# A change to a kernel

A Trainium2 kernel in raw Bass. Each change is traced through the code before it is run; then its result is given, and at the end why.

## The inputs

From the reference program:

~~~python
D_MODEL = 1024
BATCH = 1
SEQ = 1024
DEPTH = 1
DEC_BATCH = 8
DEC_SEQ = 16
PAST_LEN = 512
CHUNK = 64
LEFT_CHUNKS = 8
ATT_WINDOW = LEFT_CHUNKS * CHUNK
BAND = (LEFT_CHUNKS + 1) * CHUNK
N_HEADS = 8
HEAD_DIM = 64
D_ATT = N_HEADS * HEAD_DIM
MAX_REL = 128
D_CONV = D_MODEL // 2
CONV_W = 3
N_GROUPS = 4
EXPERTS_PER_GROUP = 8
N_EXPERTS = N_GROUPS * EXPERTS_PER_GROUP
TOP_K = 2
D_EXPERT = 512
MOE_BLOCK = 128
EPS = 1e-6
IN_SIZES = [D_ATT, D_ATT, D_ATT, D_CONV, D_CONV, D_CONV, D_MODEL, D_MODEL]
IN_COLS = sum(IN_SIZES)
IN_SPLITS = [int(i) for i in np.cumsum(IN_SIZES)[:-1]]
kernel_name = 'chunk_stream_hybrid_step'
_drawn_inputs = setup_inputs
def setup_inputs(seed: int = 0) -> dict:
    key = jax.random.key(seed)
    ks = jax.random.split(key, 27)
    nrm = lambda k, shape, s: jax.random.normal(k, shape, jnp.float32) * s
    kv_rows = min(ATT_WINDOW, PAST_LEN)
    return {
        'x_prompt': nrm(ks[0], (BATCH, SEQ, D_MODEL), 1.0),
        'x_sample': nrm(ks[1], (DEC_BATCH, DEC_SEQ, D_MODEL), 1.0),
        'cache_attn_k': nrm(ks[2], (DEPTH, DEC_BATCH, kv_rows, N_HEADS, HEAD_DIM), 1.0),
        'cache_attn_v': nrm(ks[3], (DEPTH, DEC_BATCH, kv_rows, N_HEADS, HEAD_DIM), 1.0),
        'state_conv': nrm(ks[4], (DEPTH, DEC_BATCH, CONV_W - 1, D_CONV), 1.0),
        'c_prompt': nrm(ks[5], (BATCH, D_MODEL), 1.0),
        'c_sample': nrm(ks[6], (DEC_BATCH, D_MODEL), 1.0),
        'w_ada': nrm(ks[7], (DEPTH, D_MODEL, 6 * D_MODEL), 0.5 * D_MODEL ** -0.5),
        'b_ada': nrm(ks[8], (DEPTH, 6 * D_MODEL), 0.02),
        'norm1_g': 1.0 + nrm(ks[9], (DEPTH, D_MODEL), 0.02),
        'norm2_g': 1.0 + nrm(ks[10], (DEPTH, D_MODEL), 0.02),
        'w_in': nrm(ks[11], (DEPTH, D_MODEL, IN_COLS), D_MODEL ** -0.5),
        'rel_bias': nrm(ks[12], (DEPTH, N_HEADS, 2 * MAX_REL + 1), 0.5),
        'conv_w': nrm(ks[13], (DEPTH, CONV_W, D_CONV), CONV_W ** -0.5),
        'conv_b': nrm(ks[14], (DEPTH, D_CONV), 0.02),
        'w_pa': nrm(ks[15], (DEPTH, D_ATT, D_MODEL), D_ATT ** -0.5),
        'w_pb': nrm(ks[16], (DEPTH, D_CONV, D_MODEL), D_CONV ** -0.5),
        'w_o': nrm(ks[17], (DEPTH, D_MODEL, D_MODEL), D_MODEL ** -0.5),
        'w_group': nrm(ks[18], (DEPTH, D_MODEL, N_GROUPS), D_MODEL ** -0.5),
        'b_group': nrm(ks[19], (DEPTH, N_GROUPS), 0.01),
        'w_expert': nrm(ks[20], (DEPTH, D_MODEL, N_EXPERTS), D_MODEL ** -0.5),
        'b_expert': nrm(ks[21], (DEPTH, N_EXPERTS), 0.01),
        'w_e_gate': nrm(ks[22], (DEPTH, N_EXPERTS, D_MODEL, D_EXPERT), D_MODEL ** -0.5),
        'w_e_up': nrm(ks[23], (DEPTH, N_EXPERTS, D_MODEL, D_EXPERT), D_MODEL ** -0.5),
        'w_e_down': nrm(ks[24], (DEPTH, N_EXPERTS, D_EXPERT, D_MODEL), D_EXPERT ** -0.5),
        'final_g': 1.0 + nrm(ks[25], (D_MODEL,), 0.02),
    }
def setup_inputs(seed=0):
    import zlib
    import numpy as np
    out = dict(_drawn_inputs(seed))
    spreads = {}
    factors = {'cache_attn_k': 4.921,
     'cache_attn_v': 3.829,
     'norm2_g': 5.11,
     'rel_bias': 5.226,
     'conv_b': 8.0,
     'b_group': 8.0,
     'b_expert': 8.0,
     'final_g': 2.786}
    for name, (base, spread) in spreads.items():
        noise = np.random.default_rng([zlib.crc32(name.encode()), seed]).standard_normal(out[name].shape)
        drawn = base * np.exp(spread * noise) if base else spread * noise
        out[name] = __import__('jax').numpy.asarray(drawn.astype(out[name].dtype))
    for name, factor in factors.items():
        out[name] = (out[name] * factor).astype(out[name].dtype)
    return out
~~~

## The kernel

This version passes the check below. Parts that the changes do not touch are left out, as marked.

~~~python
from contextlib import ExitStack
import concourse.bass as bass
from concourse import mybir
ALU = mybir.AluOpType
ACT = mybir.ActivationFunctionType
AX = mybir.AxisListType
F32 = mybir.dt.float32
F32R = mybir.dt.float32r
I32 = mybir.dt.int32
P = 128
D = 1024
KT = D // P
NP_TOK, SEQS, DEC = 1024, 8, 16
NS_TOK = SEQS * DEC
T = NP_TOK + NS_TOK
NPT = NP_TOK // P
NT = T // P
H, HD = 8, 64
# ... lines 19 to 22 left out
MAXREL = 128
NREL = 2 * MAXREL + 1
# ... lines 25 to 34 left out
SEQROW = SEQS
# ... lines 36 to 44 left out
def wait(eng, sem, value):
    if isinstance(value, int) and value <= 0:
        return
    eng.wait_ge(sem, value)
# ... lines 49 to 56 left out
def build(nc, x_prompt, x_sample, cache_attn_k, cache_attn_v, state_conv, c_prompt, c_sample,
# ... lines 58 to 61 left out
    with ExitStack() as ctx:
        base = (nc.sbuf_base + 63) // 64 * 64
        KB = 1024
        CONST, RING, ARENA = 0, 8 * KB + 512, 56 * KB + 512
        def at(name, shape, offset, dt=F32):
            return nc.alloc_sbuf_tensor_at(name, shape, dt, offset=base + int(offset))
# ... lines 68 to 71 left out
        def dram(name, shape, dt=F32):
            return nc.dram_tensor(name, shape, dt).ap()
        mod_d = dram("mod_d", (SEQS + 1, 6 * D))
# ... lines 75 to 79 left out
        def small(name, shape, dt=F32):
# ... lines 81 to 88 left out
        ident = small("ident", [P, P])
        before = small("before", [P, P])
# ... lines 91 to 93 left out
        sumsq = small("sumsq", [P, 4, NT])
# ... lines 95 to 117 left out
        def A(kb):
            return ARENA + kb * KB
        def X(kb):
            return RING + 8 * 4 * KB + kb * KB
        aring = [at(f"aring{j}", [P, KT, 512], RING + j * SLOT if j < 3 else A(108)) for j in range(4)]
        hTh = at("hTh", [P, KT, T], A(0), F32R)
        hTl = at("hTl", [P, KT, T], A(36), F32R)
        qT = at("qT", [P, HP, T], A(72))
        kT = at("kT", [P, HP, NP_TOK], A(90))
        kTs = at("kTs", [P, HP, NS_TOK], A(106))
# ... lines 128 to 141 stand in the diff
        g1 = at("g1", [P, D], A(104))
        bias = at("bias", [P, H, BAND], A(128))
        qz = at("qz", [P, 2, 2, P], A(148))
        S = at("S", [P, 2, BAND], X(0))
# ... lines 146 to 148 left out
        NK = PAST + DEC
# ... lines 150 to 174 left out
        x1 = at("x1", [P, NT, D], A(48))
# ... lines 176 to 184 left out
        def rt(i, shape, dt=F32):
# ... lines 186 to 220 left out
        fg = at("fg", [P, D], A(132))
        ya = at("ya", [P, NT, D], RING)
# ... lines 223 to 228 stand in the diff
            if sample:
                return Us[:, m, :, 2:], src.rearrange("p (q t) -> p q t", t=DEC)
# ... lines 231 to 238 stand in the diff
            prev_in conv_last conv_out newc_sb cu_done
            g_ready g_sig g_done wr_in
            mods2 xr_in0 xr_in1 o_done x1_done n2_sq n2_rt n2_h n2_tr n2_evac n2_log n2_lev h2_out0 h2_out1
            picks ranks rconst onehot table_ps route_done routed gathers zrow_ok y_zeroed
# ... lines 243 to 249 stand in the diff
        w_in2 = w_in[0].rearrange("(k p) n -> p k n", p=P)
        w_ada2 = w_ada[0].rearrange("(k p) n -> p k n", p=P)
# ... lines 252 to 256 left out
        NADA = 6 * D // 512
        ada_units = [cols(w_ada2, c, 512) for c in range(NADA)]
# ... lines 259 to 263 left out
        for f in range(KT):
            units.append(cols(w_in2, 24 + f, P))
            units.append(cols(w_in2, 32 + f, P))
            units.append([w_pa2[:, :, f * P:(f + 1) * P], w_pb2[:, :, f * P:(f + 1) * P]])
# ... lines 268 to 274 stand in the diff
            return 32 * (u // NSLOT + 1) + (ADA_IN if u % NSLOT < 4 else 0)
        def unit_in(u):
            return landed[u % NSLOT], landed_value(u)
        LAST_IN = [landed_value(max(u for u in range(NU) if u % NSLOT == j)) for j in range(NSLOT)]
        block = ctx.enter_context(nc.Block())
        def load_mod(eng, dst, part, signal):
            eng.dma_start(dst[:, 0, :], bass.AP(mod_d.tensor, SEQROW * 6 * D + part * D, [[0, P], [1, D]])
                          ).then_inc(signal, 16)
            for q in range(SEQS):
                eng.dma_start(dst[q * DEC:(q + 1) * DEC, 1, :],
                              bass.AP(mod_d.tensor, q * 6 * D + part * D, [[0, DEC], [1, D]])
                              ).then_inc(signal, 16)
        def vec_all(eng, dst, vec, n, signal):
            eng.dma_start(dst, bass.AP(vec.tensor, vec.offset, [[0, P], [1, n]])).then_inc(signal, 16)
        @block.sync
        def _(sp):
# ... lines 291 to 294 left out
            def load_caches():
                sp.wait_ge(s["v_out"], 32)
                sp.wait_ge(s["s_attc"], HP * NPT)
                old_keys(0)
                for q in range(SEQS):
                    if q + 1 < SEQS:
# ... lines 301 to 303 left out
                                 ).then_inc(s[f"v_in{q % 2}"], 16)
                    sp.dma_start(v16[:, q % 2, :], new_v_sample[0, q].rearrange("t h d -> t (h d)")
# ... lines 306 to 319 stand in the diff
                if u == NU - 2:
                    sp.wait_ge(s["g_ready"], 4 * 24)
                    for j in range(2):
                        sp.wait_ge(landed[j], landed_value(u - NSLOT + j))
                if u < NSLOT:
                    sp.wait_ge(s["unit_used"], min(9 + u, NADA))
                elif u < NU - 2:
                    sp.wait_ge(s["unit_used"], NADA + u - NSLOT + 1)
                for i, src in enumerate(halves):
                    sp.dma_start(ring_f[:, slot_of(u), 1, 4 * i:4 * i + 4, :], src
                                 ).then_inc(landed[u % NSLOT], 16)
            def mixture(t):
                wait(sp, s["o_done"], t - 1)
                sp.dma_start(mixr[:, t % 2], mix_d[t]).then_inc(s[f"mix_in{t % 2}"], 16)
# ... lines 334 to 341 stand in the diff
            load_mod(sp, shift2, 3, s["mods2"])
# ... lines 343 to 354 left out
            def load_gate_up(e):
                for j in range(4):
                    wait(sp, s["gu_used"], e * 4 + (j - 3))
                    sp.dma_start(place_of(j), half_of(j, e)).then_inc(landed[j], 16)
            def load_down(e):
                for j in range(4, 6):
                    wait(sp, s["d_used"], e * 2 + (j - 5))
                    sp.dma_start(place_of(j), half_of(j, e)).then_inc(landed[j], 16)
            sp.wait_ge(s["unit_used"], NADA + NU)
# ... lines 364 to 382 left out
            for t in range(NT):
                sp.wait_ge(s["f_done"], t + 1)
                dst = y_prompt[0, t * P:(t + 1) * P, :] if t < NPT else y_sample.rearrange("s t d -> (s t) d")
                sp.dma_start(dst, yo[:, t % 2, :]).then_inc(s[f"f_out{t % 2}"], 16)
            sp.wait_ge(s["f_out0"], 16 * 5)
            sp.wait_ge(s["f_out1"], 16 * 4)
# ... lines 389 to 392 left out
        def _(pool):
# ... lines 394 to 407 stand in the diff
            link(nc.gpsimd.memset(ones[:], 1.0))
            link(nc.gpsimd.memset(eps[:], EPS))
            nc.gpsimd.iota(tokid[:], [[P, NT]], base=0, channel_multiplier=1,
                           allow_small_or_imprecise_dtypes=True).then_inc(s["consts"], 1)
            pool.dma_start(relin[:], rel_bias[0]).then_inc(s["rel_in"], 16)
            with nc.allow_non_contiguous_dma("conv taps, channel-major"):
                for j in range(CW):
                    pool.dma_start(convw[:, j, :], conv_w[0, j].rearrange("(m p) -> p m", p=P)
                                   ).then_inc(s["conv_in"], 16)
                pool.dma_start(convw[:, CW, :], conv_b[0].rearrange("(m p) -> p m", p=P)
                               ).then_inc(s["conv_in"], 16)
                pool.dma_start(wr[:, :, 0:G], w_group[0].rearrange("(k p) g -> p k g", p=P)
                               ).then_inc(s["wr_in"], 16)
                pool.dma_start(wr[:, :, G:NLOG], w_expert[0].rearrange("(k p) g -> p k g", p=P)
# ... lines 422 to 433 stand in the diff
            pool.wait_ge(s["rel_out"], 16)
# ... lines 435 to 442 stand in the diff
            for h in range(6):
# ... lines 444 to 447 left out
            with pool.Fori(E, NBLK) as b:
                for j in range(D // 256):
                    pool.dma_start(y_rows[:, bass.ds(b, 1), j, :].rearrange("p b c -> p (b c)"), zrow[:]
# ... lines 451 to 474 left out
            pool.wait_ge(s["s_attc"], HP * NPT)
            pool.wait_ge(s["s_ptc"], H * NPT)
# ... lines 477 to 480 left out
            pool.wait_ge(s["ks_at"], H * SEQS)
# ... lines 482 to 492 left out
            for t in range(NT):
                wait(pool, s["x1_done"], t - 1)
                src = x_prompt[0, t * P:(t + 1) * P, :] if t < NPT else x_sample.rearrange("s t d -> (s t) d")
                pool.dma_start(xr[:, t % 2, :], src).then_inc(s[f"xr_in{t % 2}"], 16)
# ... lines 497 to 534 left out
            with pool.If(n_ov > 0):
                with pool.Fori(0, OVF) as o:
                    with pool.If(o < n_ov):
                        nc.gpsimd.tensor_copy(idx[:, 0:1], table[:, bass.ds(o + E, 1)]).then_inc(s["o_idx"], 1)
                        pool.wait_ge(s["o_idx"], o + 1)
                        pool.sem_inc(s["gathers"], 1)
                        pool.indirect_dma_start(out=xg[:, 0, :], out_offset=None, in_=h2_d,
                                                in_offset=bass.IndirectOffsetOnAxis(ap=idx[:, 0:1], axis=0)
# ... lines 543 to 547 left out
            for t in range(NT):
                wait(pool, s[f"ya_in{t % 4}"], 32 * (t // 4))
                for k, buf in enumerate((ya, yb)):
# ... lines 551 to 573 stand in the diff
                                     bias=eps[:, 0:1]).then_inc(s["n1_rt"], 1)
            square_root(0)
            for t in range(NT):
                if t + 1 < NT:
                    square_root(t + 1)
                act.wait_ge(s["n1_tr"], t + 1)
# ... lines 580 to 587 stand in the diff
                    act.wait_ge(*unit_in(u))
                    sl = slot_of(u)
                    nc.scalar.copy(ring_r[:, sl, 0], ring_f[:, sl, 1]).then_inc(s["w_hi"], 1)
# ... lines 591 to 598 stand in the diff
                    for c0, cn in TOKCH:
                        if c0 == 0:
                            weights_high_to(4 * what + m + 3)
                        act.wait_ge(s["gemm"], g + 1)
                        src = ps[:, 4 + g % 4, 0:cn]
                        if what == 0:
                            nc.scalar.mul(qT[:, m, c0:c0 + cn], src, HD ** -0.5).then_inc(s["gev_qk"], 1)
                        else:
                            for t0, tn, sample in parts(c0, cn):
                                dst = kTs[:, m, t0 - NP_TOK:t0 - NP_TOK + tn] if sample else kT[:, m, t0:t0 + tn]
                                nc.scalar.copy(dst, src[:, t0 - c0:t0 - c0 + tn]).then_inc(s["gev_qk"], 1)
                        g += 1
            weights_high_to(UV + 4)
            for i in range(5):
# ... lines 613 to 615 left out
                nc.scalar.copy(kk[:, i % 2, :], ps[:, 4 + g % 4, :]).then_inc(s["gev_kout"], 1)
                g += 1
            for t in range(NT):
                act.wait_ge(s["gemm"], g + 1)
                nc.scalar.copy(v[:, t, :], ps[:, 4 + g % 4, :]).then_inc(s["gev_v"], 1)
                g += 1
            NA = H * NPT
            def exp_rows(a):
                act.wait_ge(s["s_sb"], a + 1)
                wait(act, s["s_pt"], a - 1)
                c0 = P * (4 - min(a // 2 % NPT, 4))
# ... lines 627 to 643 left out
            def old_keys_half(q):
                act.wait_ge(s["k_tr"], q + 1)
                wait(act, s["ks_sc"], q)
                nc.scalar.copy(kcT[:, 0:2, :], bank(0, 2).rearrange("p (m c) -> p m c", m=2)
                               ).then_inc(s["k_trc"], 1)
            old_keys_half(0)
            for q in range(SEQS):
                act.wait_ge(s["ks_sb"], q + 1)
# ... lines 652 to 664 stand in the diff
                for c0, cn in TOKCH:
                    act.wait_ge(s["gemm"], g + 1)
                    for t0, tn, sample in parts(c0, cn):
                        nc.scalar.copy(*u_part(m, c0, t0, tn, sample, g)).then_inc(s["gev_conv"], 1)
# ... lines 669 to 675 left out
            nc.scalar.copy(atth[:], qT[:]).then_inc(s["b_hi"], 1)
            for m in range(HP):
# ... lines 678 to 680 left out
                nc.scalar.copy(Yh[:, m, :], Y[:, m, :]).then_inc(s["b_hi"], 1)
# ... lines 682 to 694 left out
            def mixture_high(t):
                act.wait_ge(s[f"mix_in{t % 2}"], 16 * (t // 2 + 1))
                nc.scalar.copy(mixh[:, t % 2], mixr[:, t % 2]).then_inc(s["w_hi"], 1)
            mixture_high(0)
            mixture_high(1)
            for t in range(NT):
# ... lines 701 to 710 left out
                nc.scalar.copy(h2T[:], bank(4, 2)).then_inc(s["n2_evac"], 1)
# ... lines 712 to 715 left out
            def weights_high(e, js):
                for j in js:
                    act.wait_ge(landed[j], LAST_IN[j] + (e + 1) * 16)
                    nc.scalar.copy(mhi[j][:], mraw[j][:]).then_inc(s["gu_hi" if j < 4 else "d_hi"], 1)
            def rows_high(e, r):
                act.wait_ge(s["xg_tr"], e + 1)
                wait(act, s["gu_used"], e * 4 - 4)
                nc.scalar.copy(xTh[:, r, :], bank(0, 2)).then_inc(s["xTh_ok"], 1)
            def silu(e):
                act.wait_ge(s["gu_used"], e * 4 + 2)
                wait(act, s["h_ok"], e)
                nc.scalar.activation(sg[:], bank(2), ACT.Silu).then_inc(s["silu_ok"], 1)
            def hidden_high(e):
                act.wait_ge(s["h_tr"], e + 1)
                wait(act, s["d_used"], e * 2)
                nc.scalar.copy(hhTh[:], bank(4)).then_inc(s["hTh_ok"], 1)
            def result(e, r, stored=None):
                act.wait_ge(s["d_used"], e * 2 + 2)
                wait(act, s[f"y_out{r}"], stored)
                nc.scalar.copy(yy[:, r, :], bank(5, 2)).then_inc(s["y_ok"], 1)
# ... lines 736 to 767 left out
            with act.If(n_ov > 0):
                with act.Fori(0, OVF) as o:
                    with act.If(o < n_ov):
                        act.wait_ge(s["o_w"], (o + 1) * 96)
                        for j in range(6):
                            nc.scalar.copy(mhi[j][:], mraw[j][:]).then_inc(s["o_act"], 1)
                        act.wait_ge(s["o_pe"], o * 4 + 1)
                        nc.scalar.copy(xTh[:, 0, :], bank(0, 2)).then_inc(s["o_act"], 1)
                        act.wait_ge(s["o_pe"], o * 4 + 2)
                        nc.scalar.activation(sg[:], bank(2), ACT.Silu).then_inc(s["o_act"], 1)
                        act.wait_ge(s["o_pe"], o * 4 + 4)
                        nc.scalar.copy(hhTh[:], bank(4)).then_inc(s["o_act"], 1)
                        act.wait_ge(s["o_dve"], o * 10 + 10)
                        dst = y_d.rearrange("(p b) d -> p b d", b=NBLK)[:, bass.ds(o + E, 1), :]
                        act.dma_start(dst.rearrange("p b d -> p (b d)"), yy[:, 0, :]).then_inc(s["o_out"], 16)
            def weigh(t):
# ... lines 784 to 800 stand in the diff
            V = nc.vector
# ... lines 802 to 813 stand in the diff
            dve.wait_ge(s["rel_in"], 16)
            link(V.memset(relrow[:, 0:4 * P], 0.0))
            V.tensor_scalar(relrow[:, 0:4 * P], relrow[:, 0:4 * P], relin[:, NREL - 1:NREL], None,
# ... lines 817 to 826 stand in the diff
                                hTh[:, :, t * P:(t + 1) * P].bitcast(F32), ALU.subtract).then_inc(s["n1_lo"], 1)
            for t in range(NT):
# ... lines 829 to 841 stand in the diff
            def split_rest(out, value, high, sig):
                V.tensor_tensor(out, value, high.bitcast(F32), ALU.subtract).then_inc(sig, 1)
# ... lines 844 to 851 left out
            dve.wait_ge(s["bias_in"], 16 * H)
# ... lines 853 to 856 left out
            def masked(a):
                i, h = a // 2 % NPT, 2 * (a // 2 // NPT) + a % 2
                c0 = P * (4 - min(i, 4))
# ... lines 860 to 893 left out
            dve.wait_ge(s["sb_in"], 16 * H)
            def queries(q):
                wait(dve, s["ks_sc"], q - 1)
                qv = qblk[:, q % 2, :].rearrange("p (a b) -> p a b", b=160)
                V.tensor_copy(qv[0:HD, 0:HP, 0:DEC], qT[0:HD, :, NP_TOK + q * DEC:NP_TOK + (q + 1) * DEC]).then_inc(s["qb"], 1)
# ... lines 899 to 914 left out
            for q in range(SEQS):
# ... lines 916 to 919 left out
                link(V.tensor_tensor_reduce(out=Ss[:], in0=bank(4, 2)[:, 0:NK], in1=sbias[:], scale=1.0,
                                            scalar=-3e38, op0=ALU.add, op1=ALU.max,
                                            accum_out=rowmax[:, 64 + q:65 + q]))
# ... lines 923 to 927 left out
                V.reciprocal(rinv[:, 64 + q:65 + q], rowsum[:, 64 + q:65 + q]).then_inc(s["link_dve"], 1)
# ... lines 929 to 943 left out
            for m in range(HP):
                weights_rest_to(UCV + m + 3)
                for n, (c0, cn) in enumerate(TOKCH):
                    dve.wait_ge(s["gemm"], g + 1)
                    for t0, tn, sample in parts(c0, cn):
                        dve.wait_ge(s["gev_conv"], 4 * m + n + 1 + sample)
                        dst, src = u_part(m, c0, t0, tn, sample, g)
                        V.tensor_tensor(dst, dst, src, ALU.mult).then_inc(s["cu_done"], 1)
# ... lines 952 to 961 left out
            dve.wait_ge(s["conv_in"], 16 * (CW + 1))
# ... lines 963 to 992 left out
            for i in range(24):
# ... lines 994 to 1006 left out
                V.tensor_tensor(mixc[:, 0:cn], sgA[:, 0:cn], sgB[:, 0:cn], ALU.add).then_inc(s["g_done"], 1)
# ... lines 1008 to 1017 left out
            def residual(t):
                r, side = t % 2, int(t == NPT)
# ... lines 1020 to 1022 left out
                V.tensor_tensor(x1[:, t, :], x1[:, t, :], xr[:, r, :], ALU.add).then_inc(s["x1_done"], 1)
            def log_bias(t):
                dve.wait_ge(s["n2_log"], t + 1)
                V.tensor_tensor(logits[:, t, :], ps[:, 6, 0:NLOG], br[:], ALU.add).then_inc(s["n2_lev"], 1)
            dve.wait_ge(s["wr_in"], 64)
            residual(0)
            for t in range(NT):
                r, side = t % 2, int(t == NPT)
# ... lines 1031 to 1036 left out
                link(V.scalar_tensor_tensor(out=h2[:, r, :], in0=x1[:, t, :], scalar=sumsq[:, 1, t:t + 1],
                                            in1=scale2[:, side, :], op0=ALU.mult, op1=ALU.mult))
                V.tensor_tensor(h2[:, r, :], h2[:, r, :], shift2[:, side, :], ALU.add).then_inc(s["n2_h"], 1)
                if t + 2 < NT:
                    mixture_rest(t + 2)
                if t + 1 < NT:
                    residual(t + 1)
# ... lines 1044 to 1049 stand in the diff
                return row.unsqueeze(1).to_broadcast([P, NT, n])
            def first_max(out, src, mx, n, buf, m2):
                link(V.tensor_reduce(mx, src, AX.X, ALU.max))
                link(V.tensor_tensor(buf, src, b3(mx, n), ALU.is_equal))
                link(V.tensor_tensor(buf, buf, c3(tieb[:, 0:n], n), ALU.mult))
# ... lines 1055 to 1077 left out
            V.tensor_tensor(picked[:], o1[:], o2[:], ALU.add).then_inc(s["ranks"], 1)
# ... lines 1079 to 1112 left out
            for k in range(2):
# ... lines 1114 to 1121 left out
                V.tensor_tensor(oneblk[:, ch, 0:NBLK], oneblk[:, ch, 0:NBLK].bitcast(F32), b3(tokid[:], NBLK),
                                ALU.mult).then_inc(s["onehot"], 1)
# ... lines 1124 to 1146 left out
            def hidden(e):
# ... lines 1148 to 1150 left out
                V.tensor_tensor(hh[:], sg[:], bank(3), ALU.mult).then_inc(s["h_ok"], 1)
# ... lines 1152 to 1177 left out
            with dve.If(n_ov > 0):
                with dve.Fori(0, OVF) as o:
                    with dve.If(o < n_ov):
# ... lines 1181 to 1187 left out
                        V.tensor_tensor(hh[:], sg[:], bank(3), ALU.mult).then_inc(s["o_dve"], 1)
# ... lines 1189 to 1191 left out
                        V.tensor_copy(yy[:, 0, :], bank(5, 2)).then_inc(s["o_dve"], 1)
            dve.wait_ge(s["mods3"], 16 * 10)
            def combine(t):
                side = int(t == NPT)
                dve.wait_ge(s[f"ya_in{t % 4}"], 32 * (t // 4 + 1))
                dve.wait_ge(s["f_w"], t + 1)
                link(V.scalar_tensor_tensor(out=ya[:, t, :], in0=yb[:, t, :], scalar=wts[:, 1, t:t + 1],
                                            in1=ya[:, t, :], op0=ALU.mult, op1=ALU.add))
                link(V.tensor_tensor(ya[:, t, :], ya[:, t, :], gate2[:, side, :], ALU.mult))
                wait(dve, s["f_sq"], 2 * t)
# ... lines 1202 to 1216 stand in the diff
            pe.wait_ge(s["consts"], 1)
            pe.wait_ge(s["c_silu"], 1)
            n = SEQS + 1
            for k in range(KT):
                last = tr(ps[:, 6, k * n:(k + 1) * n], c_sb[:, k * P:(k + 1) * P], ident[0:n, 0:n])
# ... lines 1222 to 1239 stand in the diff
                    last = tr(bank(2 * r, 2)[:, k * P:(k + 1) * P], ht[:, r, k * P:(k + 1) * P], ident[:])
                last.then_inc(s["n1_tr"], 1)
            pe.wait_ge(s["n1_lo"], NT)
            pe.wait_ge(s["mod_sb"], NADA)
# ... lines 1244 to 1255 left out
            def release(u):
                pe.wait_ge(s["gemm"], used[1])
                if u + 1 > used[0]:
                    pe.sem_inc(s["unit_used"], u + 1 - used[0])
# ... lines 1260 to 1278 left out
            for i in range(5):
                b = group("gev_kout", i + 1)
                for m in range(HP):
                    src = kT[:, m, (4 + i) * P:(5 + i) * P] if i < 4 else kTs[:, m, :]
# ... lines 1283 to 1332 left out
            def att_t(pair):
                pe.wait_ge(s["s_at"], pair + 1)
                wait(pe, s["s_attc"], pair)
                tr(ps[:, 7, 0:P], attt[:, pair % 2, :], ident[:]).then_inc(s["s_att"], 1)
# ... lines 1337 to 1348 left out
            pe.wait_ge(s["s_attc"], HP * NPT)
# ... lines 1350 to 1370 left out
            for q in range(SEQS):
# ... lines 1372 to 1376 left out
                wait(pe, s["ks_at"], H * q)
                for c in range(4):
                    tr(ps[:, 6, c * P:(c + 1) * P], Ps[:, c * P:(c + 1) * P], ident[:])
                tr(ps[0:DEC, 5, P:2 * P], Ps[:, PAST:NK], ident[:]).then_inc(s["ks_pt"], 1)
# ... lines 1381 to 1385 left out
                mm(ps[:, 7, :], PTs[0:DEC, 4, :], v16[:, r, :], start=False, stop=True).then_inc(s["ks_pv"], 1)
# ... lines 1387 to 1392 left out
            pe.wait_ge(s["ks_at"], H * SEQS)
# ... lines 1394 to 1407 left out
            for i in range(24):
# ... lines 1409 to 1414 left out
                for kind, (sl, un, k0, kn, xh, xl, br) in enumerate((
# ... lines 1416 to 1427 left out
                    if i % 3 == 0 and f > 0 and kind == 0:
                        pe.wait_ge(s["g_ready"], 4 * i)
                        pe.sem_inc(s["unit_used"], 3)
            pe.wait_ge(s["g_ready"], 4 * 24)
            pe.sem_inc(s["unit_used"], 3)
# ... lines 1433 to 1444 left out
            for t in range(NT):
# ... lines 1446 to 1449 left out
                for k in range(KT):
                    last = tr(bank(4, 2)[:, k * P:(k + 1) * P], h2[:, t % 2, k * P:(k + 1) * P], ident[:])
# ... lines 1452 to 1454 left out
                for k in range(KT):
                    last = mm(ps[:, 6, 0:NLOG], h2T[:, k * P:(k + 1) * P], wr[:, k, :],
                              start=(k == 0), stop=(k == KT - 1))
                last.then_inc(s["n2_log"], 1)
# ... lines 1459 to 1464 stand in the diff
            mm(ps[:, 1, 0:NT * E], ones[:], pv, start=True, stop=True).then_inc(s["ranks"], 1)
            for j in range(2 * NT):
                if j % NT == 0:
                    pe.wait_ge(s["onehot"], 2 * (j // NT) + 2)
                last = mm(ps[:, 2, 0:NBP], onerow[:, j, :], oneblk[:, j, :], start=(j == 0), stop=(j == 2 * NT - 1))
# ... lines 1470 to 1577 left out
    for i, shape in enumerate(_OUTS):
# ... lines 1579 to 1582 left out
~~~

## The check

Each version is built for the chip and then run in the instruction-level simulator with its race detector on. The run must end, and the outputs must be finite and agree with the reference within bounds. A version can fail by a data race, a semaphore race, a deadlock, NaN or inf, wrong values, a read of memory that it has not written, or a refusal by the build. The simulator fills memory that was never written with NaN and refuses most reads of bytes that still belong to an earlier tile. The race detector takes semaphore waits and drains, with what follows from them, as order. Queue order serves between TensorE's matmuls and transposes, except in the row-tile case below; on another engine it does not order a compute instruction's write after an earlier compute instruction's read, whatever the distance. It also counts as data races, when nothing orders them, two engines on one PSUM bank and 32-partition quadrant, reads included; two matmuls from different row tiles of one tiling mode into one bank and quadrant; and two Pool instructions in which different Q7 cores both read or both write the same 16 partitions, the cores being counted from each operand's start partition. A wait on an engine's compute instruction covers its earlier compute instructions. Most reads of SBUF or PSUM bytes last written under another tensor's name are refused, padding included.

## Change 1, to the kernel above

~~~diff
--- before.py
+++ after.py
@@ -128,14 +128,14 @@
         v = at("v", [P, NT, DA], A(108))
         kk = at("kk", [P, 2, DA], A(144))
         zrow = at("zrow", [P, 256], A(149))
-        bada0 = at("bada0", [SEQS + 1, 4 * 512], A(60))
         relin = at("relin", [H, NREL], A(148.5))
         relrow = at("relrow", [H, P - 1 + BAND], A(124))
         c_sb = at("c_sb", [SEQS + 1, D], A(124))
         cT = at("cT", [P, KT, SEQS + 1], A(128))
-        modc = at("modc", [SEQS + 1, 2, 512], A(128.5))
-        bada1 = at("bada1", [SEQS + 1, 8 * 512], A(132.5))
-        xt = at("xt", [P, 2, D], A(72))
+        modc = at("modc", [SEQS + 1, 3, 512], A(128.5))
+        bada = at("bada", [SEQS + 1, 3, 512], A(134.5))
+        spread = at("spread", [SEQS + 1, 2, P], A(149.5))
+        xts = [at(f"xt{j}", [P, D], A(72 + 4 * j) if j < 2 else A(140.5 + 4 * (j - 2))) for j in range(4)]
         ht = at("ht", [P, 2, D], A(80))
         scale1 = at("scale1", [P, 2, D], A(88))
         shift1 = at("shift1", [P, 2, D], A(96))
@@ -223,6 +223,7 @@
         yb = at("yb", [P, NT, D], RING + 36 * KB)
         yo = at("yo", [P, 2, D], RING + 72 * KB)
         yq = at("yq", [P, D], RING + 80 * KB)
+        ys = at("ys", [P, 2, D], RING + 84 * KB)
         ps = psum("ps", [P, 8, 512])
         def u_part(m, c0, t0, tn, sample, g):
             src = ps[:, 4 + g % 4, t0 - c0:t0 - c0 + tn]
@@ -231,8 +232,8 @@
             return U[:, m, 2 + t0:2 + t0 + tn], src
         def bank(b, n=1):
             return ps[:, b:b + n, :].rearrange("p b c -> p (b c)")
-        names = """consts conv_in c_in badain c_silu cT_ps cT_sb unit_used mod_sb mod_out0 mod_out1 rel_in rel_sb rel_out
-            mods1 x_in0 x_in1 n1_sq n1_rt n1_h n1_tr n1_evac
+        names = """consts conv_in c_in c_silu cT_ps cT_sb unit_used mod_sb mod_out0 mod_out1 mod_out2 bc_ps bc_sb rel_in rel_sb rel_out
+            mods1 x_in0 x_in1 x_in2 x_in3 n1_sq n1_rt n1_h n1_tr n1_evac
             gemm gev_qk gev_kout gev_v gev_prev gev_conv qz_ok kk_out v_out bias_in bias_ok
             s_scores s_sb s_p s_pt s_ptc s_pv s_at s_att s_attc
             k_in0 k_in1 v_in0 v_in1 sb_in w_hi w_lo n1_lo b_hi b_lo mix_out mix_in0 mix_in1 k_tr k_trc qb ks_sc ks_sb ks_p ks_ev ks_pt ks_ptc ks_pv ks_att ks_at
@@ -243,7 +244,7 @@
             xg_in0 xg_in1 idxc xg_tr xTh_ok xTl_ok gu_hi gu_lo d_hi d_lo gu_used d_used
             silu_ok h_ok h_tr hTh_ok hTl_ok y_ok y_out0 y_out1
             o_w o_idx o_xg o_pe o_act o_dve o_dn o_out
-            mods3 ya_in0 ya_in1 ya_in2 ya_in3 f_w f_sq f_rt f_out0 f_out1 f_done
+            mods3 ya_in0 ya_in1 ya_in2 ya_in3 f_w f_sq f_rt f_ri f_sc f_out0 f_out1 f_done
             link_dve link_pool""".split()
         s = {n: sem(n) for n in names}
         landed = [sem(f"landed{i}") for i in range(NSLOT)]
@@ -268,7 +269,9 @@
         UO = len(units)
         units += [cols(w_o2, j, P) for j in range(KT)]
         NU = len(units)
-        ADA_IN = 32 * (NADA // 4)
+        LEAD = 5
+        MOD_OUT = [16 * len([u for u in range(4, NADA) if u % 3 == r]) for r in range(3)]
+        ADA_IN = 48 * (NADA // 4)
         def slot_of(u):
             return u % NSLOT if u < NU - 2 else u - (NU - 8)
         def landed_value(u):
@@ -306,14 +309,13 @@
                                  ).then_inc(s[f"v_in{q % 2}"], 16)
                 sp.wait_ge(s["ks_at"], H * SEQS)
             for u, halves in enumerate(ada_units):
-                if u == 8:
-                    for r in range(2):
-                        sp.wait_ge(s[f"mod_out{r}"], 16 * 2)
-                    load_mod(sp, scale1, 1, s["mods1"])
-                    load_mod(sp, shift1, 0, s["mods1"])
                 wait(sp, s["unit_used"], u - 3)
                 for i, src in enumerate(halves):
                     sp.dma_start(aring[u % 4][:, 4 * i:4 * i + 4, :], src).then_inc(landed[u % 4], 16)
+                wait(sp, s["mod_sb"], u - 2)
+                sp.dma_start(bada[:, u % 3, :],
+                             bass.AP(b_ada.tensor, b_ada.offset + u * 512, [[0, SEQS + 1], [1, 512]])
+                             ).then_inc(landed[u % 4], 16)
             for u, halves in enumerate(units):
                 if u == UCV:
                     load_caches()
@@ -334,8 +336,8 @@
             sp.wait_ge(s["mix_out"], 16 * 24)
             mixture(0)
             mixture(1)
-            for r in range(2):
-                sp.wait_ge(s[f"mod_out{r}"], 8 * NADA)
+            for r in range(3):
+                sp.wait_ge(s[f"mod_out{r}"], MOD_OUT[r])
             load_mod(sp, gate1, 2, s["mods2"])
             vec_all(sp, g2[:], norm2_g, D, s["mods2"])
             load_mod(sp, scale2, 4, s["mods2"])
@@ -394,14 +396,22 @@
             link = Link(pool, s["link_pool"])
             def row_all(src):
                 return src.partition_broadcast(P)
-            pool.dma_start(c_sb[0:SEQS, :], c_sample).then_inc(s["c_in"], 16)
-            pool.dma_start(c_sb[SEQS:SEQS + 1, :], c_prompt).then_inc(s["c_in"], 16)
-            for b, c0 in ((bada0, 0), (bada1, 4 * 512)):
-                pool.dma_start(b[:], bass.AP(b_ada.tensor, b_ada.offset + c0, [[0, SEQS + 1], [1, b.shape[1]]])
-                               ).then_inc(s["badain"], 16)
             link(nc.gpsimd.memset(ident[:], 0.0))
-            link(nc.gpsimd.affine_select(out=ident[:], in_=ident[:], compare_op=ALU.not_equal, fill=1.0,
-                                         base=0, pattern=[[-1, P]], channel_multiplier=1))
+            nc.gpsimd.affine_select(out=ident[:], in_=ident[:], compare_op=ALU.not_equal, fill=1.0,
+                                    base=0, pattern=[[-1, P]], channel_multiplier=1).then_inc(s["consts"], 1)
+            def x_rows(t):
+                src = x_prompt[0, t * P:(t + 1) * P, :] if t < NPT else x_sample.rearrange("s t d -> (s t) d")
+                pool.dma_start(xts[t % 4][:], src).then_inc(s[f"x_in{t % 4}"], 16)
+            for t in range(4):
+                x_rows(t)
+            link(nc.gpsimd.memset(spread[:], 1.0))
+            link(nc.gpsimd.affine_select(out=spread[:, 0, :], in_=spread[:, 0, :], compare_op=ALU.is_ge, fill=0.0,
+                                         base=-SEQROW, pattern=[[0, P]], channel_multiplier=1))
+            link(nc.gpsimd.affine_select(out=spread[:, 1, :], in_=spread[:, 1, :], compare_op=ALU.is_ge, fill=0.0,
+                                         base=0, pattern=[[1, P]], channel_multiplier=-DEC))
+            nc.gpsimd.affine_select(out=spread[:, 1, :], in_=spread[:, 1, :], compare_op=ALU.is_ge, fill=0.0,
+                                    base=DEC - 1, pattern=[[-1, P]], channel_multiplier=DEC
+                                    ).then_inc(s["consts"], 1)
             link(nc.gpsimd.memset(before[:], 1.0))
             link(nc.gpsimd.affine_select(out=before[:], in_=before[:], compare_op=ALU.is_gt, fill=0.0,
                                          base=0, pattern=[[1, P]], channel_multiplier=-1))
@@ -422,12 +432,9 @@
                                ).then_inc(s["wr_in"], 16)
             vec_all(pool, br[:, 0:G], b_group, G, s["wr_in"])
             vec_all(pool, br[:, G:NLOG], b_expert, E, s["wr_in"])
-            for t in range(2):
-                pool.dma_start(xt[:, t, :], x_prompt[0, t * P:(t + 1) * P, :]).then_inc(s[f"x_in{t}"], 16)
-            for t in range(2, NT):
-                pool.wait_ge(s["n1_h"], t - 1)
-                src = x_prompt[0, t * P:(t + 1) * P, :] if t < NPT else x_sample.rearrange("s t d -> (s t) d")
-                pool.dma_start(xt[:, t % 2, :], src).then_inc(s[f"x_in{t % 2}"], 16)
+            for t in range(4, NT):
+                pool.wait_ge(s["n1_h"], t - 3)
+                x_rows(t)
             pool.wait_ge(s["rel_sb"], 2)
             pool.dma_start(relrow_d, relrow[:].unsqueeze(1).to_broadcast([H, P, P - 1 + BAND])
                            ).then_inc(s["rel_out"], 16)
@@ -435,8 +442,8 @@
             pool.wait_ge(s["n1_h"], NT)
             pool.wait_ge(s["n1_tr"], NT)
             RW = P - 1 + BAND
-            for r in range(2):
-                pool.wait_ge(s[f"mod_out{r}"], 8 * NADA)
+            for r in range(3):
+                pool.wait_ge(s[f"mod_out{r}"], MOD_OUT[r])
             def head_bias(h):
                 pool.dma_start(bias[:, h, :], bass.AP(relrow_d.tensor, h * P * RW + P - 1, [[RW - 1, P], [1, BAND]])
                                ).then_inc(s["bias_in"], 16)
@@ -551,23 +558,34 @@
                     pool.indirect_dma_start(out=buf[:, t, :], out_offset=None, in_=y_d,
                                             in_offset=bass.IndirectOffsetOnAxis(ap=dest[:, k, t:t + 1], axis=0)
                                             ).then_inc(s[f"ya_in{t % 4}"], 16)
+            for t in range(NT):
+                pool.wait_ge(s["f_sc"], t + 1)
+                if t >= 2:
+                    pool.wait_ge(s[f"f_out{t % 2}"], 16 * (t // 2))
+                nc.gpsimd.tensor_tensor(out=yo[:, t % 2, :], in0=ys[:, t % 2, :], in1=fg[:], op=ALU.mult
+                                        ).then_inc(s["f_done"], 1)
         @block.scalar
         def _(act):
+            act.dma_start(c_sb[0:SEQS, :], c_sample).then_inc(s["c_in"], 16)
+            act.dma_start(c_sb[SEQS:SEQS + 1, :], c_prompt).then_inc(s["c_in"], 16)
             vec_all(act, g1[:], norm1_g, D, s["mods1"])
             act.wait_ge(s["c_in"], 32)
             nc.scalar.activation(c_sb[:], c_sb[:], ACT.Silu).then_inc(s["c_silu"], 1)
             def modulation_out(u):
                 act.wait_ge(s["mod_sb"], u + 1)
-                act.dma_start(mod_d[:, u * 512:(u + 1) * 512], modc[:, u % 2, :]
-                              ).then_inc(s[f"mod_out{u % 2}"], 16)
-            for u in range(4):
-                modulation_out(u)
-            act.wait_ge(s["consts"], 1)
+                act.dma_start(mod_d[:, u * 512:(u + 1) * 512], modc[:, u % 3, :]
+                              ).then_inc(s[f"mod_out{u % 3}"], 16)
+            for u in range(2):
+                act.wait_ge(s["bc_ps"], u + 1)
+                for side in range(2):
+                    nc.scalar.copy(shift1[:, side, u * 512:(u + 1) * 512], bank(6 + side)).then_inc(s["bc_sb"], 1)
+            modulation_out(4)
+            act.wait_ge(s["consts"], 3)
             def square_root(t):
                 r = t % 2
-                act.wait_ge(s[f"x_in{r}"], 16 * (t // 2 + 1))
+                act.wait_ge(s[f"x_in{t % 4}"], 16 * (t // 4 + 1))
                 wait(act, s["n1_tr"], t - 1)
-                nc.scalar.activation(ht[:, r, :], xt[:, r, :], ACT.Square, accum_out=sumsq[:, 0, t:t + 1]
+                nc.scalar.activation(ht[:, r, :], xts[t % 4][:], ACT.Square, accum_out=sumsq[:, 0, t:t + 1]
                                      ).then_inc(s["n1_sq"], 1)
                 act.wait_ge(s["n1_sq"], t + 1)
                 nc.scalar.activation(sumsq[:, 1, t:t + 1], sumsq[:, 0, t:t + 1], ACT.Sqrt, scale=1.0 / D,
@@ -580,8 +598,8 @@
                 b = 2 * (t % 2)
                 nc.scalar.copy(hTh[:, :, t * P:(t + 1) * P], bank(b, 2).rearrange("p (k c) -> p k c", k=KT)
                                ).then_inc(s["n1_evac"], 1)
-                if 4 + t < NADA:
-                    modulation_out(4 + t)
+                if LEAD + t < NADA:
+                    modulation_out(LEAD + t)
             highs = [0]
             def weights_high_to(n):
                 for u in range(highs[0], min(n, NU)):
@@ -591,8 +609,8 @@
                 highs[0] = max(highs[0], min(n, NU))
             weights_high_to(2)
             act.wait_ge(s["rel_out"], 16)
-            for r in range(2):
-                act.wait_ge(s[f"mod_out{r}"], 8 * NADA)
+            for r in range(3):
+                act.wait_ge(s[f"mod_out{r}"], MOD_OUT[r])
             g = 0
             for what in range(2):
                 for m in range(HP):
@@ -652,13 +670,13 @@
                 wait(act, s["ks_pt"], q)
                 nc.scalar.activation(Ps[:], Ss[:], ACT.Exp, bias=negmax[:, 64 + q:65 + q],
                                      accum_out=rowsum[:, 64 + q:65 + q]).then_inc(s["ks_p"], 1)
-                if q + 1 < SEQS:
-                    old_keys_half(q + 1)
                 act.wait_ge(s["ks_pt"], q + 1)
                 wait(act, s["ks_pv"], q)
                 nc.scalar.copy(PTs[:, 0:4, :], ps[:, 6, :].rearrange("p (j c) -> p j c", c=P)
                                ).then_inc(s["ks_ptc"], 1)
                 nc.scalar.copy(PTs[0:DEC, 4, :], ps[0:DEC, 5, P:2 * P]).then_inc(s["ks_ptc"], 1)
+                if q + 1 < SEQS:
+                    old_keys_half(q + 1)
             g0 = g
             for m in range(HP):
                 weights_high_to(UCC + m + 3)
@@ -784,17 +802,25 @@
                 act.wait_ge(s[f"ya_in{t % 4}"], 32 * (t // 4 + 1))
                 nc.scalar.activation(ya[:, t, :], ya[:, t, :], ACT.Copy, scale=wts[:, 0, t:t + 1]
                                      ).then_inc(s["f_w"], 1)
+            def scaled(t):
+                act.wait_ge(s["f_ri"], t + 1)
+                wait(act, s["f_done"], t - 1)
+                nc.scalar.activation(ys[:, t % 2, :], x1[:, t, :], ACT.Copy, scale=sumsq[:, 3, t:t + 1]
+                                     ).then_inc(s["f_sc"], 1)
             weigh(0)
             weigh(1)
             for t in range(NT):
                 if t + 2 < NT:
                     weigh(t + 2)
+                if t >= 1:
+                    scaled(t - 1)
                 act.wait_ge(s["f_sq"], 2 * t + 1)
                 nc.scalar.activation(yq[:], x1[:, t, :], ACT.Square, accum_out=sumsq[:, 2, t:t + 1]
                                      ).then_inc(s["f_sq"], 1)
                 act.wait_ge(s["f_sq"], 2 * t + 2)
                 nc.scalar.activation(sumsq[:, 3, t:t + 1], sumsq[:, 2, t:t + 1], ACT.Sqrt, scale=1.0 / D,
                                      bias=eps[:, 0:1]).then_inc(s["f_rt"], 1)
+            scaled(NT - 1)
         @block.vector
         def _(dve):
             link = Link(dve, s["link_dve"])
@@ -802,12 +828,13 @@
             dve.wait_ge(s["cT_ps"], 1)
             V.tensor_copy(cT[:], ps[:, 6, 0:KT * (SEQS + 1)].rearrange("p (k s) -> p k s", k=KT)
                           ).then_inc(s["cT_sb"], 1)
-            dve.wait_ge(s["badain"], 32)
             def modulation(u):
                 dve.wait_ge(s["unit_used"], u + 1)
-                wait(dve, s[f"mod_out{u % 2}"], 16 * (u // 2))
-                bada, b0 = (bada0, u) if u < 4 else (bada1, u - 4)
-                V.tensor_tensor(modc[:, u % 2, :], ps[0:SEQS + 1, 4 + u % 2, :], bada[:, b0 * 512:(b0 + 1) * 512],
+                if u >= 7:
+                    dve.wait_ge(s[f"mod_out{u % 3}"], 16 * len(range(4 + (u - 4) % 3, u, 3)))
+                elif u >= 3:
+                    dve.wait_ge(s["bc_ps"], min(u - 2, 4))
+                V.tensor_tensor(modc[:, u % 3, :], ps[0:SEQS + 1, 4 + u % 2, :], bada[:, u % 3, :],
                                 ALU.add).then_inc(s["mod_sb"], 1)
             for u in range(4):
                 modulation(u)
@@ -817,10 +844,15 @@
                             ALU.add).then_inc(s["rel_sb"], 1)
             n = P - 1 + BAND - 4 * P
             V.tensor_copy(relrow[:, 4 * P:], bass.AP(relin, n, [[NREL, H], [-1, n]])).then_inc(s["rel_sb"], 1)
-            dve.wait_ge(s["mods1"], 16 * (1 + 2 * 9))
-            for r in range(2):
-                link(V.scalar_tensor_tensor(out=scale1[:, r, :], in0=scale1[:, r, :], scalar=1.0, in1=g1[:],
-                                            op0=ALU.add, op1=ALU.mult))
+            modulation(4)
+            dve.wait_ge(s["mods1"], 16)
+            for u in range(2, 4):
+                dve.wait_ge(s["bc_ps"], u + 1)
+                half = slice((u - 2) * 512, (u - 1) * 512)
+                for side in range(2):
+                    V.scalar_tensor_tensor(out=scale1[:, side, half], in0=bank(6 + side), scalar=1.0,
+                                           in1=g1[:, half], op0=ALU.add, op1=ALU.mult).then_inc(s["bc_sb"], 1)
+            dve.wait_ge(s["bc_sb"], 8)
             def rows_rest(t):
                 dve.wait_ge(s["n1_evac"], t + 1)
                 V.tensor_tensor(hTl[:, :, t * P:(t + 1) * P], bank(2 * (t % 2), 2).rearrange("p (k c) -> p k c", k=KT),
@@ -829,13 +861,11 @@
                 r, side = t % 2, int(t == NPT)
                 dve.wait_ge(s["n1_rt"], t + 1)
                 link(V.reciprocal(sumsq[:, 1, t:t + 1], sumsq[:, 1, t:t + 1]))
-                link(V.scalar_tensor_tensor(out=ht[:, r, :], in0=xt[:, r, :], scalar=sumsq[:, 1, t:t + 1],
+                link(V.scalar_tensor_tensor(out=ht[:, r, :], in0=xts[t % 4][:], scalar=sumsq[:, 1, t:t + 1],
                                             in1=scale1[:, side, :], op0=ALU.mult, op1=ALU.mult))
                 V.tensor_tensor(ht[:, r, :], ht[:, r, :], shift1[:, side, :], ALU.add).then_inc(s["n1_h"], 1)
-                if 4 + t < NADA:
-                    modulation(4 + t)
-                if t == 1:
-                    dve.wait_ge(s["mod_sb"], 4)
+                if LEAD + t < NADA:
+                    modulation(LEAD + t)
                 if t >= 1:
                     rows_rest(t - 1)
             rows_rest(NT - 1)
@@ -1044,6 +1074,7 @@
                 log_bias(t)
             dve.wait_ge(s["n2_lev"], NT)
             dve.wait_ge(s["rconst"], 1)
+            dve.wait_ge(s["consts"], 3)
             def b3(x2, n):
                 return x2.unsqueeze(2).to_broadcast([P, NT, n])
             def c3(row, n):
@@ -1202,15 +1233,10 @@
                 V.tensor_tensor(x1[:, t, :], x1[:, t, :], ya[:, t, :], ALU.add).then_inc(s["f_sq"], 1)
             combine(0)
             for t in range(NT):
-                r = t % 2
                 if t + 1 < NT:
                     combine(t + 1)
                 dve.wait_ge(s["f_rt"], t + 1)
-                if t >= 2:
-                    dve.wait_ge(s[f"f_out{r}"], 16 * (t // 2))
-                link(V.reciprocal(sumsq[:, 3, t:t + 1], sumsq[:, 3, t:t + 1]))
-                V.scalar_tensor_tensor(out=yo[:, r, :], in0=x1[:, t, :], scalar=sumsq[:, 3, t:t + 1],
-                                       in1=fg[:], op0=ALU.mult, op1=ALU.mult).then_inc(s["f_done"], 1)
+                V.reciprocal(sumsq[:, 3, t:t + 1], sumsq[:, 3, t:t + 1]).then_inc(s["f_ri"], 1)
         @block.tensor
         def _(pe):
             mm, tr = nc.tensor.matmul, nc.tensor.transpose
@@ -1222,18 +1248,28 @@
             last.then_inc(s["cT_ps"], 1)
             pe.wait_ge(s["cT_sb"], 1)
             def modulation(u):
-                pe.wait_ge(landed[u % 4], 32 * (u // 4 + 1))
+                pe.wait_ge(landed[u % 4], 48 * (u // 4 + 1))
                 wait(pe, s["mod_sb"], u - 1)
                 for k in range(KT):
                     last = mm(ps[0:n, 4 + u % 2, :], cT[:, k, :], aring[u % 4][:, k, :],
                               start=(k == 0), stop=(k == KT - 1))
                 last.then_inc(s["unit_used"], 1)
-            for u in range(4):
+            def spread_rows(u):
+                if u == 0:
+                    pe.wait_ge(s["consts"], 2)
+                pe.wait_ge(s["mod_sb"], u + 1)
+                wait(pe, s["bc_sb"], 2 * u)
+                for side in range(2):
+                    last = mm(ps[:, 6 + side, :], spread[:, side, :], modc[:, u % 3, :], start=True, stop=True)
+                last.then_inc(s["bc_ps"], 1)
+            for u in range(LEAD + 1):
                 modulation(u)
+                if 1 <= u <= 4:
+                    spread_rows(u - 1)
             for t in range(NT):
                 r = t % 2
-                if 4 + t < NADA:
-                    modulation(4 + t)
+                if 1 <= t < NADA - LEAD:
+                    modulation(LEAD + t)
                 pe.wait_ge(s["n1_h"], t + 1)
                 wait(pe, s["n1_lo"], t - 1)
                 for k in range(KT):
@@ -1459,6 +1495,7 @@
                 if t + 2 == NT:
                     pe.wait_ge(s["o_done"], NT)
                     pe.sem_inc(s["unit_used"], KT)
+            pe.wait_ge(s["consts"], 3)
             pe.wait_ge(s["ranks"], 1)
             pv = picked[:].rearrange("p t e -> p (t e)")
             mm(ps[:, 0, 0:NT * E], before[:], pv, start=True, stop=True)
~~~

### Trace

1. Hunks in order.
- Layout: `bada0`, `bada1`, `xt` go. New: `modc` [9,3,512] at A(128.5), `bada` [9,3,512] at A(134.5), `spread` [9,2,128] at A(149.5), `xts[0..3]` at A(72), A(76), A(140.5), A(144.5).
- `ys` [P,2,D] at RING+84 KB.
- Semaphores: `badain` goes; new `mod_out2 bc_ps bc_sb x_in2 x_in3 f_ri f_sc`.
- `LEAD = 5`, `MOD_OUT`, `ADA_IN = 48 * 3`.
- SP: a `bada` DMA per unit on `landed[u % 4]`; the `load_mod` of `scale1`/`shift1` goes; three `mod_out` waits.
- Pool: `ident` raises `consts`; four x loads; `spread` built; later x loads; final multiply into `yo`.
- ACT: `c_sb` loads, copies of banks 6, 7 into `shift1`, `consts` 3, `xts`, `old_keys_half` moved, `scaled`.
- DVE: new `modulation` waits, `scale1` from banks 6, 7, tail cut to the reciprocal.
- PE: `landed` 48, `spread_rows` into banks 6, 7, loop bounds, `consts` 3.

2. Space. `modc` is 6 KB: 128.5–134.5. `bada` 134.5–140.5. `xts[2]` 140.5–144.5, `xts[3]` 144.5–148.5, `relin` (1028 bytes) 148.5–149.504. `spread` starts at 149.5 KB = byte 153088; `relin` starts at 152064 and ends at 153092. The two overlap by 4 bytes: the last element `relin[:, 256]` on partitions 0–7 and `spread[0:8, 0, 0]`. This is followed in step 3. `spread` ends at 150.5, where `zrow` ended at 150; the total cannot be formed. `ys` lies at RING+84..92 KB, after `yq` (80..84); RING+48 KB is A(0), so it is A(36)–A(44), below `x1` at A(48).

3. The overlap of `relin` and `spread`. Writers on Pool, in order: `link(nc.gpsimd.memset(spread[:], 1.0))`, the linked select on `spread[:, 0, :]`, the selects on side 1 (`consts` becomes 2), then later `pool.dma_start(relin[:], rel_bias[0]).then_inc(s["rel_in"], 16)`. Taking `link` as a wait after each instruction, the writes to `spread[:, 0, :]` complete before the DMA is issued. The DMA then writes 257 floats per partition, and the last lands on `spread[0:8, 0, 0]`, under the name `relin`.
Reader: `mm(ps[:, 6 + side, :], spread[:, side, :], modc[:, u % 3, :], ...)` for u = 0..3, side 0 reading all 128 columns of partitions 0–8, column 0 among them. Its waits are `consts >= 2`, `mod_sb >= u + 1`, `bc_sb >= 2u`.
Is the DMA issue ordered after these reads? Between `consts` 2 and the `relin` DMA, Pool only runs its own links and `iota`; no wait on PE. So it is not.
Are the reads ordered after the DMA completion? DVE runs `modulation(0..3)` before `dve.wait_ge(s["rel_in"], 16)`, so `mod_sb` 1..4 carries no `rel_in`. `spread_rows(0)` has `bc_sb >= 0`, skipped; `spread_rows(1)` and `(2)` wait on `bc_sb` 2, 4, raised by ACT copies that wait only on `bc_ps`. PE's `modulation(1)` waits on `landed[1]` alone. `spread_rows(3)` waits on `bc_sb >= 6`, raised by DVE after `rel_in`, so it surely reads after the DMA landed.
Finding: for u = 0, 1, 2 the DMA write and the matmul read of the same four bytes are unordered; for u = 3 the matmul reads bytes last written as `relin`.

4. Which comes first in time? `spread_rows(0)` needs the `c_sb` load, Silu, transposes, the `cT` copy, two 2 MiB ada units (128 × 8 × 512 × 4 bytes) landed, 16 fp32 matmuls and the DVE add. The `relin` DMA needs only some ten short Pool instructions and four DMA issues, and moves 8 KB. It probably lands before the first `spread` read. At that read the bytes are both unordered against the DMA and last written under another name. Which check speaks first the Trainium skill does not say. Were neither raised, `spread[0:8, 0, 0]` would hold `rel_bias[h, 256]` in place of 0, corrupting token row 0 of each prompt tile's shift and scale.

5. `zrow` (149–150) also covers `spread` and `relin`. Its writer is left out; not judged.

6. Ada counts. Each unit adds 16 + 16 + 16 = 48; u = 0, 4, 8 give 48, 96, 144 = `ADA_IN`. SP issues unit u after `unit_used >= u - 3`, which follows PE's wait on unit u−4's value, so the counts do not mix. `bada[:, u % 3]` is rewritten after `mod_sb >= u - 2`, the read by `modulation(u - 3)`. DVE reads it after `unit_used >= u + 1`, which follows the `landed` wait. Ordered.

7. `modc` slots. u = 3 waits `bc_ps >= 1` (slot 0 read by spread 0); u = 4, 5, 6 wait 2, 3, 4 for spreads 1, 2, 3. u = 7: `range(4, 7, 3)` gives 16 on `mod_out1` (unit 4's store); u = 10 gives 32; u = 11, `range(5, 11, 3)`, 32 on `mod_out2`. `MOD_OUT` = [32, 48, 48] for units {6,9}, {4,7,10}, {5,8,11}; ACT stores 4, then 5..11 at t = 0..6. The totals agree.

8. Progress. PE order: mod0, mod1, sp0, mod2, sp1, mod3, sp2, mod4, sp3, mod5. DVE mod3 needs sp0; mod4 needs sp1; then the scale steps raise `bc_sb` to 6 after `bc_ps` 3, releasing sp3; PE mod5 needs `mod_sb >= 4`. ACT's `modulation_out(4)` needs `mod_sb` 5, reached before the scale steps. In the t loop PE mod(5+t) waits `mod_sb >= 4+t`, raised at DVE trip t−2. DVE mod7 (t = 2) needs unit 4's store, already issued. No cycle.

9. Banks 6, 7. The `cT` copy out of bank 6 precedes sp0 through `cT_sb`. Each spread waits for both readers of the previous one; `bc_sb` 1–4 come from ACT, and 5–8 from DVE only after `bc_ps` 3, which needs 4. `dve.wait_ge(s["bc_sb"], 8)` orders `shift1` and `scale1` before use. `consts` increments 1, 2, 3 are on one engine with links between them.

10. x ring. Load t ≥ 4 waits `n1_h >= t - 3`, the finish of trip t−4 in that slot; ACT waits 16·(t//4+1): t = 8 needs 48 on `x_in0` (t = 0, 4, 8). `bias` over A(128)–A(148) loads after `n1_h >= NT` and all `mod_out`.

11. Tail. `scaled(t)` waits `f_ri >= t+1` and `f_done >= t-1`, freeing the `ys` slot; Pool waits `f_sc` and `f_out` before writing `yo`. Pool's read of `fg` follows `mods3` via DVE → `f_ri` → `f_sc`. The moved `old_keys_half(q+1)` involves PE lines 1372–1387, mostly left out; not judged.

12. Weighing. The four-byte overlap is certain on every schedule and is met in the prologue, before the unjudged places. It is a DMA write unordered against three matmul reads, and a foreign-name read at u = 3 at the latest. Since the DMA likely lands before the first read, the refusal of a read under another tensor's name competes closely with the race report; the first access to trip is that read, and the forecast is the foreign-name refusal, with the data race second.

Verdict before the run: it reads memory that it has not written, or goes out of bounds (chance of passing: 3 in 100).

### Result

The version failed with a data race.

~~~text
RaceCondition: Single-core race (core 0)
READ(spread_107) without proper synchronization with prior op WRITE(relin_101) that updates rel_in to 16, but this READ only waited on rel_in >= 0. The prior op is SDMA packets on SWDGE queue 0 (qPoolDynamic) engines 0,1,2,3,4,5,6,7 (#4 on engine 0).
Prior Instruction I-691 :  PL DMACopy out=[dt.float32@relin_101_set:[[257, 8], [1, 257]]] in=[dt.float32@in_rel_bias_dram_set:[[257, 8], [1, 257]]] queue=qPoolDynamic mode=Copy oob_is_err=True cce_op=AluOpType.bypass single_packet=False ant_dge_precooked=False  update:S[rel_in]+=16
Current Instruction I-4690 :  PE Matmult wait:S[mod_sb]>=1 out=[dt.float32@ps_set+3072:[[4096, 128], [1, 512]]] in=[dt.float32@modc_105_set:[[1536, 9], [1, 512]], dt.float32@spread_107_set:[[256, 9], [1, 128]]] start_tensor_calc=True stop_tensor_calc=True tile_size=(32, 128) tile_position=(0, 0) 
~~~

## Trying a fix

Step 3 found this fault: the `relin` DMA, I-691, which raises `rel_in` by 16, writes `relin[:, 256]` over `spread[0:8, 0, 0]`, while the `spread_rows(0)` matmul, I-4690, waits for `mod_sb` at 1 and counts `rel_in` only from 0. Separate bytes are needed; A(60), left free by `bada0`, supplies them.

~~~diff
--- before.py
+++ after.py
@@ -135,5 +135,5 @@
         modc = at("modc", [SEQS + 1, 3, 512], A(128.5))
         bada = at("bada", [SEQS + 1, 3, 512], A(134.5))
-        spread = at("spread", [SEQS + 1, 2, P], A(149.5))
+        spread = at("spread", [SEQS + 1, 2, P], A(60))
         xts = [at(f"xt{j}", [P, D], A(72 + 4 * j) if j < 2 else A(140.5 + 4 * (j - 2))) for j in range(4)]
         ht = at("ht", [P, 2, D], A(80))
~~~

`spread` now takes A(60) to A(61), clear of `relin` and `zrow`. Only `hTl` shares it in the printed prologue. `rows_rest(0)` writes `hTl` after DVE waits for `bc_sb` at 8, and the last increments follow `bc_ps` at 4, so after all spread matmuls. No count changes and the arena top falls. The remaining risk is a second fault, mainly the moved `old_keys_half` against left-out TensorE lines. A pass is likely. Chance of passing: 85 in 100.

The patched version passed the check.

The run confirms that at A(60) `spread` clears every check, and that the forecast's feared second fault in the moved `old_keys_half` did not appear; the patched version was not run on a chip. The patch cures the fault: separate bytes, no added wait or count, every part of the change kept. It also parts `spread` from `zrow`. Whether the arena top falls, as the try says, cannot be told from the printed lines, since other tensors are placed in lines left out.

## Why change 1 failed

The rule is the race detector's: semaphore waits or drains, with what follows from them, must order a compute instruction's read of bytes that a DMA also writes after that DMA's completion, or the DMA's issue after the completed read. Neither held here. Before the change `relin` stood at the same offset, but `spread` and its TensorE readers did not exist, and DVE, which reads `relin`, waits for `rel_in` first.

By the code a chip would be harmed too (not run): `spread_rows(3)` always follows the DMA and reads `rel_bias[h, 256]` where 0 belongs, spoiling partition 0 of `scale1[:, 0, 512:1024]`.

The trace in hindsight. Steps 2 and 3 found the real pair, and their byte and semaphore counts recount correctly. Step 12 ranked it wrongly: "the first access to trip is that read, and the forecast is the foreign-name refusal, with the data race second." It rested on step 4's timing estimate, "It probably lands before the first `spread` read", and on an unchecked assumption that the name check speaks first once the DMA has landed.

Step 3 already held the better ranking. At u = 0 no semaphore chain joins the `relin` DMA and the matmul in either direction, so the race stands at the first read on every schedule. The foreign-name read was certain only at u = 3, three spreads later, and merely likely at u = 0. The message agrees with the timing estimate, naming the DMA as the prior op, and still reports the race. Step 5's overlap of `zrow` with `spread` is gone from the patched version; its overlap with `relin`, older than the change, remains and passed.

To carry over. When a hand-placed buffer is added, compute its neighbours' ends in bytes, since a row of 257 floats overruns a 1 KB gap by four. Where no semaphore wait or drain, with what follows from them, orders in either direction a compute instruction's first read of the shared bytes and the other tensor's DMA write, rank the race, which holds on every schedule, above a foreign-name read that depends on timing.
